# A change to a kernel

A Trainium2 kernel in Tile. Each change is traced through the code before it is run; then its result is given, and at the end why.

## The inputs

From the reference program:

~~~python
D_MODEL = 1024
BATCH = 1
SEQ = 256
DEPTH = 2
N_MEM = 256
D_MIX = D_MODEL
CONV_HEADS = 4
CONV_DIM = D_MIX // 4
CONV_WIDTH = 3
REC_HEADS = 4
REC_DIM = D_MIX // 2
REC_HEAD_DIM = REC_DIM // REC_HEADS
REC_EXPAND = 128
REC_FDIM = REC_HEADS * REC_EXPAND
CHUNK = 64
POOL_DIM = D_MIX - CONV_DIM - REC_DIM
POOL_WINDOWS = (2, 4, 8, 16)
POOL_GROUP = POOL_DIM // len(POOL_WINDOWS)
D_IN = 3 * CONV_DIM + 2 * REC_FDIM + 2 * REC_DIM + POOL_DIM
CA_HEADS = 4
CA_HEAD_DIM = D_MODEL // CA_HEADS
D_FF = 2816
ALPHA = (2.0 * DEPTH) ** 0.25
BETA = (8.0 * DEPTH) ** -0.25
LN_EPS = 1e-5
RMS_EPS = 1e-6
HEAD_DIM = 64
ROPE_THETA = 10000.0
EPS = 1e-6
Q_BLOCK = 128
A_HEADS = 4
MOBA_BLOCK = 256
MOBA_TOPK = 3
B_HEADS = 8
B_KV_HEADS = 2
WINDOW = 128
C_HEADS = 4
C_HALF = HEAD_DIM // 2
N_BRANCH = 3
CONV_W = 3
A_W = A_HEADS * HEAD_DIM
B_QW = B_HEADS * HEAD_DIM
B_KVW = B_KV_HEADS * HEAD_DIM
C_W = C_HEADS * HEAD_DIM
IN_COLS = sum(IN_SIZES)
_drawn_inputs = setup_inputs
def setup_inputs(seed=0):
    out = dict(first_inputs(seed))
    for name, value in second_inputs(seed + 1).items():
        if name != "x":
            out[name + "_2"] = value
    return out
def setup_inputs(seed=0):
    import zlib
    import numpy as np
    out = dict(_drawn_inputs(seed))
    spreads = {}
    factors = {'rec_norm_g': 8.0,
     'pool_scale': 8.0,
     'attn_norm_2': 2.759,
     'qn_a_2': 8.0,
     'kn_a_2': 8.0,
     'qn_b_2': 8.0,
     'kn_b_2': 8.0,
     'sinks_2': 5.985,
     'qn_c_2': 6.21,
     'kn_c_2': 5.924,
     'lam_k1_2': 6.246,
     'subln_2': 4.83,
     'mlp_norm_2': 3.692,
     'conv_b_2': 6.39}
    for name, (base, spread) in spreads.items():
        noise = np.random.default_rng([zlib.crc32(name.encode()), seed]).standard_normal(out[name].shape)
        drawn = base * np.exp(spread * noise) if base else spread * noise
        out[name] = __import__('jax').numpy.asarray(drawn.astype(out[name].dtype))
    for name, factor in factors.items():
        out[name] = (out[name] * factor).astype(out[name].dtype)
    return out
~~~

## The kernel

This version passes the check below. Parts that the changes do not touch are left out, as marked.

~~~python
from contextlib import ExitStack
import numpy as np
import concourse.bass as bass
import concourse.tile as tile
from concourse import mybir
from concourse.masks import make_identity
F32 = mybir.dt.float32
F32R = mybir.dt.float32r
U8 = mybir.dt.uint8
AF = mybir.ActivationFunctionType
OP = mybir.AluOpType
AX = mybir.AxisListType
PSUM = bass.MemoryType.PSUM
D = 1024
DEPTH = 2
DFF = 2816
NC_FF = DFF // 256
# ... lines 18 to 22 left out
MIX_ORDER = (0, 1, 6, 7, 2, 3, 4, 5)
def _slabs(w, kts=None):
    k, n = w.shape
    kts = list(range(k // 128)) if kts is None else list(kts)
# ... lines 27 to 41 left out
    return np.concatenate(out, axis=0)
# ... lines 43 to 51 left out
def _pack(i):
# ... lines 53 to 124 left out
    def rope(dim):
        inv = 1.0 / (f(10000.0) ** (np.arange(0, dim, 2, dtype=f) / f(dim)))
        ang = np.arange(256, dtype=f)[:, None] * inv.astype(f)[None, :]
        c, s = np.cos(ang).astype(f), np.sin(ang).astype(f)
        return np.concatenate([c, c], axis=1), np.concatenate([-s, s], axis=1)
    c64, s64 = rope(64)
# ... lines 131 to 155 stand in the diff
        self.big = ctx.enter_context(tc.tile_pool(name="big", bufs=self.SLOTS))
        self.mid = ctx.enter_context(tc.tile_pool(name="mid", bufs=8))
        self.acc = ctx.enter_context(tc.tile_pool(name="acc", bufs=4, space=PSUM))
# ... lines 159 to 165 stand in the diff
        self.uses = {}
        self.nload = 0
        self.nprep = 0
# ... lines 169 to 174 stand in the diff
        return self.mid.tile([128, 256], dtype, tag="m", name=name)
# ... lines 176 to 254 stand in the diff
            cell = {}
            def out(c=c, cell=cell):
                if "p" not in cell:
                    cell["p"] = self.bank(self.acc, "lin")
                return cell["p"]
            half = len(kts) // 2
            for s in range(2):
                units = []
                for j in range(half):
                    k = s * half + j
                    b = blocks[c * (len(kts) // 2) + k // 2]
# ... lines 266 to 272 stand in the diff
        for j in range(n):
# ... lines 274 to 296 left out
    def setup(self):
        nc, ins, sm = self.nc, self.ins, self.small
        self.h = [None, None]
        self.xt = [None, None]
        for hf in range(2):
# ... lines 302 to 307 left out
        def const(key, shape, dtype=F32):
            t = sm.tile(shape, dtype, name=key)
# ... lines 310 to 319 stand in the diff
        self.nc.gpsimd.dma_start(lv[:, :768], ins["levels"])
# ... lines 321 to 355 left out
    def layer_norm(self, hf, banks, scale, gb, to_x=True, tail=None):
# ... lines 357 to 369 left out
        self.rsqrt(ve, 1)
# ... lines 371 to 383 stand in the diff
        if tail is not None:
            yield from tail(hf)
    def hidden(self, hf, ps, hts):
        nc = self.nc
# ... lines 388 to 394 stand in the diff
        hts.append(ht)
    def ffn_phase(self, hidden, finish):
        nf = NC_FF
# ... lines 398 to 402 left out
        blocks = {}
# ... lines 404 to 406 left out
        for hf in range(2):
# ... lines 408 to 415 left out
            for kind, c in order:
                bl = blocks[kind, c]
                if kind == "G":
# ... lines 419 to 423 left out
                    for s in range(2):
                        units = []
                        for j in range(4):
                            k = 4 * s + j
# ... lines 428 to 441 stand in the diff
                        for n in range(2):
                            units.append((bl[j], 512 * n, 512,
# ... lines 444 to 464 stand in the diff
        zfq, vg, zc, self.mix, self.rec = [None] * 2, [None] * 2, [None] * 2, [None] * 2, [None] * 2
        self.va, self.ka, self.pua, self.uta = None, None, None, None
        chains = {}
        def done(hf):
            def f(c, ps):
# ... lines 470 to 484 left out
                else:
                    nc.vector.tensor_tensor(zc[hf][:, 512:768], zc[hf][:, 256:512], ps[:, 0:256], OP.mult)
                    nc.scalar.activation(zc[hf][:, 768:1024], ps[:, 256:512], AF.Copy)
                    chains["c", hf] = self.spawn(self.conv_pool(hf, l, zc))
            return f
# ... lines 490 to 496 stand in the diff
        def done_out(hf):
            def f(c, ps):
                banks[hf].append(ps)
# ... lines 500 to 510 stand in the diff
    def new_mix(self, hf):
        if self.mix[hf] is None:
            self.mix[hf] = self.new_xt("mix")
        return self.mix[hf]
    def scores(self, hf, l, zfq):
# ... lines 516 to 522 stand in the diff
            nc.scalar.activation(ft[:, :512], tp, AF.Copy)
# ... lines 524 to 537 left out
                nc.tensor.matmul(out[:, 128 * j:128 * j + 128], k[:, j, :], q[:, j, :], start=True, stop=True)
# ... lines 539 to 553 stand in the diff
            nb = 64 // m
# ... lines 555 to 564 left out
            if m < 64:
# ... lines 566 to 571 stand in the diff
                for b in range(nb):
                    s0, t0 = 2 * m * b, 2 * m * b + m
# ... lines 574 to 592 stand in the diff
        for j in range(4):
            s = slice(128 * j, 128 * j + 128)
            nc.tensor.matmul(ps[:, s], S[:, j, :], vg[hf][:, s], start=True, stop=(hf == 0))
            if hf == 1:
                nc.tensor.matmul(ps[:, s], r["X"][:, j, :], vg[0][:, s], start=False, stop=True)
        on = self.b4("on")
# ... lines 599 to 604 left out
        for j in range(4):
# ... lines 606 to 612 stand in the diff
            kt = 2 + j
            self.split_scaled(mix[kt // 4], kt % 4, tp[:, 128 * j:128 * j + 128], self.cols1[l][:, 8 + j:9 + j])
    def conv_pool(self, hf, l, zcs):
# ... lines 616 to 622 stand in the diff
        ut = self.tiny([128, 2, 130], "ut")
# ... lines 624 to 627 left out
        self.uta = ut
# ... lines 629 to 635 left out
# ... lines 636 to 642 stand in the diff
# ... lines 643 to 646 left out
            else:
# ... lines 648 to 650 left out
# ... lines 651 to 657 stand in the diff
            for e in range(2):
                g = 2 * j + e
# ... lines 660 to 666 stand in the diff
        tok = []
        for mh in range(2):
            mm = self.b4("mem")
# ... lines 670 to 684 stand in the diff
            nc.scalar.activation(self.kT[c][:, :, 128 * mh:128 * mh + 128],
                                 tp.rearrange("p (a s) -> p a s", a=4), AF.Copy)
        def done_k(mh):
# ... lines 688 to 694 stand in the diff
                if c == 0:
                    self.v[mh] = self.b4("v")
                nc.scalar.activation(self.v[mh][:, 512 * c:512 * c + 512], ps, AF.Copy)
# ... lines 698 to 716 stand in the diff
# ... lines 717 to 723 left out
            for e in range(2):
                s = slice(256 * e, 256 * e + 256)
                nc.scalar.activation(p[:, s], ps[:, s], AF.Exp, bias=mx[:, 2 + e:3 + e], scale=1.0 / 16,
                                     accum_out=mx[:, 4 + e:5 + e])
            nc.vector.reciprocal(mx[:, 4:6], mx[:, 4:6])
# ... lines 729 to 739 stand in the diff
# ... lines 740 to 748 left out
        def done_q(hf):
            def f(c, ps):
                qt = self.b4("qt")
                nc.scalar.activation(qt[:, :512], ps, AF.Copy)
                ch[hf, c] = self.spawn(attend(hf, c, qt))
            return f
# ... lines 755 to 760 stand in the diff
        def done_o(hf):
            def f(c, ps):
                banks[hf].append(ps)
# ... lines 764 to 774 stand in the diff
        self.rope = []
        for hf in range(2):
# ... lines 777 to 779 left out
        self.cols2 = []
        for l in range(DEPTH):
            t = self.small.tile([128, 17], F32, name=f"cols2{l}")
            nc.gpsimd.dma_start(t, ins["cols2"][l])
# ... lines 784 to 790 stand in the diff
# ... lines 791 to 793 left out
        for hf in range(2):
# ... lines 795 to 817 left out
    def rms(self, hf, cols):
        nc = self.nc
        x = self.h[hf]
        xn = self.b4("xn")
        ss = self.tiny([128, 1], "xss")
        nc.scalar.activation(xn, x, AF.Square, accum_out=ss)
# ... lines 824 to 834 stand in the diff
                self.split_scaled(self.xt[hf][j], i, tp[:, 128 * i:128 * i + 128], cols[:, k:k + 1])
    def residual(self, hf, banks, cols):
# ... lines 837 to 860 left out
        for (h0, h1, tb) in tabs:
# ... lines 862 to 869 left out
    def mixer2(self, l):
# ... lines 871 to 875 left out
        ch = {}
        def tab(kind, hf, qk):
            return self.tab[kind, hf][:, :, qk, :]
        def qk_chain(hf, ps, nh, w, tabs, key, kb=False):
# ... lines 880 to 886 stand in the diff
                self.qk2[hf][tl] = self.b4("qkT")
            dst = self.qk2[hf][tl][:, o0:o0 + n]
            nc.scalar.activation(dst, tp[:, :n], AF.Copy)
# ... lines 890 to 918 left out
        for hf in range(2):
# ... lines 920 to 927 left out
            units = [(b2[k // 4], 256 * (k % 4), 256, lambda k=k, xf=xf: xf(k), out, k == 0, k == 7)
                     for k in range(8)]
            segs.append(Seg(units, None, lambda cell=cell, d=d: d(4, cell.pop("p"))))
# ... lines 931 to 946 stand in the diff
            yf = self.xget(lambda hf=hf: self.yt[hf])
            for n in range(2):
# ... lines 949 to 953 left out
                def part(brs, n=n, hf=hf, cell=cell):
                    g = self.gate[hf]
                    s = slice(512 * n, 512 * n + 512)
                    if self.mg[hf] is None:
                        self.mg[hf] = self.b4("mg")
                    mg = self.mg[hf]
                    for br in brs:
                        ps = cell.pop(br)
                        if br == 1:
                            nc.vector.tensor_tensor(mg[:, s], ps, g[1][:, s], OP.mult)
                        else:
                            nc.vector.tensor_tensor(g[br][:, s], ps, g[br][:, s], OP.mult)
# ... lines 966 to 982 stand in the diff
            def f(c, ps):
                banks[hf].append(ps)
                if c == 1:
# ... lines 986 to 998 stand in the diff
        nk = 128 * (hf + 1)
        ps = self.bank(self.wps, "as")
# ... lines 1001 to 1013 left out
    def pv(self, hf, p3, n, w, vcol):
        nc = self.nc
        nk = hf + 1
        tiles = [(i, kh) for i in range(n) for kh in range(nk)]
        pT = self.b4("pT")
        for g in range(0, len(tiles), 4):
# ... lines 1020 to 1033 stand in the diff
            self.split(yt[kt0 // 4], kt0 % 4, tp[:, 0:128 * n], n)
# ... lines 1035 to 1063 left out
    def attn_a(self, hf, ch):
        yield from self.wait(ch, [("qa", 0), ("qa", hf)])
# ... lines 1066 to 1068 left out
        on = self.k1("aon")
# ... lines 1070 to 1076 stand in the diff
    def attn_b(self, hf, ch):
        yield from self.wait(ch, [("kb", 0), ("kb", hf), ("qb", hf), ("a", hf)])
# ... lines 1079 to 1081 left out
        on = self.b4("bon")[:, :512]
        n = 4 if hf == 0 else 2
        for t0 in range(0, 4, n):
# ... lines 1085 to 1091 stand in the diff
    def attn_c(self, hf, ch):
        nc = self.nc
        yield from self.wait(ch, [("qc", 0), ("qc", hf), ("b", hf)])
# ... lines 1095 to 1097 left out
        on = self.k1("con")
        for h in range(4):
            p3 = self.group_scores(hf, [(32 * h, 32, 128 * t, 256 + 128 * t) for t in range(2)], q, ks, False)
            pv, sm = self.softmax_group(p3, 2, nk, 32 ** -0.5)
# ... lines 1102 to 1108 stand in the diff
        sq = self.k1("csq").rearrange("p (h d) -> p h d", h=4)
        ss = self.tiny([128, 4], "css")
# ... lines 1111 to 1116 left out
    def mlp(self, l, last):
        nc = self.nc
        edge = {}
        cv = self.conv2.rearrange("p (c j k) -> p c j k", c=NC_FF, j=4)
# ... lines 1121 to 1127 stand in the diff
            w = cv[:, c]
            for j in range(4):
                nc.scalar.activation(y[:, j, :], t4[:, j, :], AF.Identity, bias=w[:, j, 3:4], scale=w[:, j, 2:3])
            for j in range(4):
                for k, s in ((1, 1), (0, 2)):
                    nc.vector.scalar_tensor_tensor(y[:, j, s:], t4[:, j, :128 - s], w[:, j, k:k + 1], y[:, j, s:],
                                                   OP.mult, OP.add)
            if hf == 0:
                e = self.tiny([128, 4, 2], "edge", bufs=6)
                nc.vector.tensor_copy(e, t4[:, :, 126:128])
                edge[c] = e
            else:
                e = edge.pop(c)
                x = self.tiny([128, 4, 3], "edgx", bufs=2)
                nc.vector.tensor_tensor(x[:, :, 0:2], e, w[:, :, 0:1].to_broadcast([128, 4, 2]), OP.mult)
# ... lines 1143 to 1187 stand in the diff
def kernel(**inputs):
    import concourse.bacc as _bacc
    from concourse.bass_utils import run_bass_kernel_spmd as _run
    arrays = _pack({k: np.asarray(v) for k, v in inputs.items()})
    nc = _bacc.Bacc("TRN2", target_bir_lowering=False, num_devices=1)
    ins = {k: nc.dram_tensor(f"in_{k}_dram", a.shape, mybir.dt.from_np(a.dtype), kind="ExternalInput").ap()
           for k, a in arrays.items()}
# ... lines 1195 to 1199 left out
~~~

## The check

Each version is built for the chip and then run in the instruction-level simulator with its race detector on. The run must end, and the outputs must be finite and agree with the reference within bounds. A version can fail by a data race, a semaphore race, a deadlock, NaN or inf, wrong values, a read of memory that it has not written, or a refusal by the build. The simulator fills memory that was never written with NaN and refuses most reads of bytes that still belong to an earlier tile. Tile gives a tile its slot at its first write; tiles of one tag take their slots in the order in which the code first writes them, while other ready work may be reordered; a deadlock over slots is found when the kernel is built. The race detector takes semaphore waits and drains, with what follows from them, as order. Queue order serves between TensorE's matmuls and transposes, except in the row-tile case below; on another engine it does not order a compute instruction's write after an earlier compute instruction's read, whatever the distance. It also counts as data races, when nothing orders them, two engines on one PSUM bank and 32-partition quadrant, reads included; two matmuls from different row tiles of one tiling mode into one bank and quadrant; and two Pool instructions in which different Q7 cores both read or both write the same 16 partitions, the cores being counted from each operand's start partition. A wait on an engine's compute instruction covers its earlier compute instructions. Most reads of SBUF or PSUM bytes last written under another tensor's name are refused, padding included.

## Change 1, to the kernel above

~~~diff
--- before.py
+++ after.py
@@ -131,25 +131,57 @@
     c32, s32 = rope(32)
     a["rope"] = np.concatenate([c64, s64, c32, s32], axis=1).reshape(2, 128, 192)
     return {k: np.ascontiguousarray(v) for k, v in a.items()}
+class At(float):
+    pass
 class Chain:
-    def __init__(self, gen, ready):
-        self.gen, self.ready, self.done = gen, ready, False
-    def step(self, now):
+    def __init__(self, kern, gen):
+        self.k, self.gen, self.ready, self.done = kern, gen, kern.t, False
+    def step(self):
+        k = self.k
+        outer, k.mark = k.mark, k.t
         try:
             d = next(self.gen)
-            self.ready = max(now, self.ready) + (d or 0.0)
         except StopIteration:
-            self.done = True
+            d, self.done = None, True
+        if d is None or self.done:
+            self.ready = max(k.mark, k.t)
+        elif isinstance(d, At):
+            self.ready = max(d, k.t)
+        elif isinstance(d, float):
+            self.ready = k.t + d
+        else:
+            self.ready = max(k.t, k.when[d.tensor.name])
+        k.mark = outer
 class Seg:
-    def __init__(self, units, pre=None, post=None):
-        self.units, self.pre, self.post = units, pre, post
+    def __init__(self, units, deps=None, post=None):
+        self.units, self.deps, self.post = units, deps, post
+class Engine:
+    def __init__(self, kern, key, eng):
+        self.k, self.key, self.eng = kern, key, eng
+    def __getattr__(self, name):
+        fn = getattr(self.eng, name)
+        def call(*args, **kw):
+            r = fn(*args, **kw)
+            self.k.issued(self.key, name, [a for a in list(args) + list(kw.values()) if hasattr(a, "tensor")],
+                          kw.get("accum_out") is not None)
+            return r
+        return call
+class Engines:
+    def __init__(self, kern, nc):
+        self.tensor = Engine(kern, "pe", nc.tensor)
+        self.scalar = Engine(kern, "act", nc.scalar)
+        self.vector = Engine(kern, "dve", nc.vector)
+        self.gpsimd = Engine(kern, "pool", nc.gpsimd)
+        self.sync = Engine(kern, "sp", nc.sync)
 class Kernel:
     LAG = 3
-    UNIT = 0.65
     RAW = 4
     SLOTS = 40
+    LATENCY = {"pe": 0.25, "act": 0.25, "dve": 0.2, "pool": 0.25}
     def __init__(self, ctx, tc, ins, out, nblocks, debug=None):
-        self.tc, self.nc, self.ins, self.out = tc, tc.nc, ins, out
+        self.tc, self.ins, self.out = tc, ins, out
+        self.raw_nc = tc.nc
+        self.nc = Engines(self, tc.nc)
         self.debug = debug
         self.nblocks = nblocks
         self.small = ctx.enter_context(tc.tile_pool(name="small", bufs=1))
@@ -159,7 +191,12 @@
         self.wps = ctx.enter_context(tc.tile_pool(name="wps", bufs=2, space=PSUM))
         self.tps = ctx.enter_context(tc.tile_pool(name="tps", bufs=2, space=PSUM))
         ctx.enter_context(tc.manual_schedule())
-        self.t = 0.0
+        self.mark = 0.0
+        self.free = dict.fromkeys(("pe", "act", "dve", "pool", "sp", "dma"), 0.0)
+        self.when = {}
+        self.read = {}
+        self.psum = {}
+        self.banks = {}
         self.chains = []
         self.raw = {}
         self.blk = {}
@@ -169,6 +206,10 @@
         self.live = 0
         self.ring = 12
         self.nblk = 0
+        self.used = 0
+        self.half = ([], [])
+        self.pos = [0, 0]
+        self.todo = None
     def b4(self, name, dtype=F32):
         return self.big.tile([128, 1024], dtype, tag="b", name=name)
     def k1(self, name, dtype=F32):
@@ -176,79 +217,183 @@
     def tiny(self, shape, name, bufs=2, dtype=F32):
         return self.small.tile(shape, dtype, tag=name, name=name, bufs=bufs)
     def bank(self, pool, name):
-        return pool.tile([128, 512], F32, tag="p", name=name)
+        t = pool.tile([128, 512], F32, tag="p", name=name)
+        used = self.banks.setdefault(id(pool), [])
+        n = 4 if pool is self.acc else 2
+        self.psum[t.tensor.name] = self.when[t.tensor.name] = \
+            self.psum[used[-n]] if len(used) >= n else 0.0
+        used.append(t.tensor.name)
+        return t
+    @property
+    def t(self):
+        return self.free["pe"]
+    @t.setter
+    def t(self, v):
+        self.free["pe"] = v
+    def issued(self, key, name, aps, accum):
+        names = [a.tensor.name for a in aps]
+        start = self.free[key]
+        if name == "dma_start":
+            start = max(self.free["dma"], self.t, self.when.get(names[1], 0.0))
+            size = 4e-6 * float(np.prod(aps[0].shape))
+            self.free["dma"] = start + size / 0.33
+            end = start + 2.0 + size / 0.33
+            self.when[names[0]] = end
+            return
+        for n in names:
+            start = max(start, self.when.get(n, 0.0))
+        start = max(start, self.read.get(names[0], 0.0))
+        size = max(int(np.prod(a.shape[1:])) for a in aps)
+        ptr = sum(1 for a in aps[1:] if int(np.prod(a.shape[1:])) == 1) if size > 1 else 0
+        if key == "pe":
+            n = int(np.prod(aps[2].shape[1:])) if name == "matmul" else 256
+            if name == "matmul" and aps[1].dtype == F32:
+                n *= 4
+            dur = 0.0026 + n / 2400.0
+        elif key == "act":
+            dur = (size + 80) / 1200.0 + 0.093 * (ptr + accum)
+        elif key == "dve":
+            fast = name in ("tensor_scalar", "tensor_copy") and names[1] not in self.psum
+            cyc = size * (0.5 if fast else 8.0 if name == "reciprocal" else 1.0)
+            dur = (cyc + 68 + 62 * ptr) / 960.0
+        else:
+            dur = 0.7
+        end = start + dur
+        self.free[key] = end
+        for n in names[1:]:
+            self.read[n] = max(end, self.read.get(n, 0.0))
+        end += self.LATENCY[key]
+        self.when[names[0]] = max(end, self.when.get(names[0], 0.0))
+        for n in names:
+            if n in self.psum:
+                self.psum[n] = max(self.psum[n], end)
+        self.mark = max(self.mark, end)
     def load_more(self):
         while self.nload < min(self.nblocks, self.nprep + self.RAW):
             n = self.nload
             self.raw[n] = self.b4("raw")
             self.nc.sync.dma_start(self.raw[n], self.ins["w_stream"][n])
             self.nload += 1
+    def prep_one(self):
+        nc = self.nc
+        n = self.nprep
+        self.load_more()
+        hi, lo = self.b4("wh", F32R), self.b4("wl", F32R)
+        raw = self.raw.pop(n)
+        for e in ("act", "dve"):
+            self.free[e] = max(self.free[e], self.t - 1.0)
+        mark = self.mark
+        nc.scalar.activation(hi, raw, AF.Copy)
+        nc.vector.tensor_tensor(lo, raw, hi.bitcast(F32), OP.subtract)
+        self.mark = mark
+        self.blk[n] = (hi, lo)
+        self.nprep += 1
+        self.live += 1
+        self.load_more()
     def prep_more(self):
-        nc = self.nc
         while self.nprep < self.nblocks and self.live < self.ring:
-            n = self.nprep
-            self.load_more()
-            hi, lo = self.b4("wh", F32R), self.b4("wl", F32R)
-            raw = self.raw.pop(n)
-            nc.scalar.activation(hi, raw, AF.Copy)
-            nc.vector.tensor_tensor(lo, raw, hi.bitcast(F32), OP.subtract)
-            self.blk[n] = (hi, lo)
-            self.nprep += 1
-            self.live += 1
-            self.load_more()
+            spare = self.nprep - self.used
+            if spare >= 3 and self.free["dve"] > self.t + 0.3:
+                break
+            self.prep_one()
     def take(self, k):
         b = list(range(self.nblk, self.nblk + k))
         self.nblk += k
         return b
-    def spawn(self, gen, delay=0.0):
-        c = Chain(gen, self.t + delay)
+    def spawn(self, gen):
+        c = Chain(self, gen)
         self.chains.append(c)
         return c
     def pump(self):
-        for c in list(self.chains):
-            while not c.done and c.ready <= self.t:
-                c.step(self.t)
-            if c.done and c in self.chains:
-                self.chains.remove(c)
-    def need(self, c):
-        while c is not None and not c.done:
-            self.t = max(self.t, c.ready)
-            self.pump()
-    def run(self, seg):
-        nc = self.nc
-        if seg.pre:
-            seg.pre()
+        again = True
+        while again:
+            again = False
+            for c in list(self.chains):
+                while not c.done and c.ready <= self.t:
+                    c.step()
+                    again = True
+                if c.done and c in self.chains:
+                    self.chains.remove(c)
+        self.prep_more()
+    def idle(self, until=None):
+        nxt = [c.ready for c in self.chains]
+        if until is not None:
+            nxt.append(until)
+        assert nxt, "nothing left to wait for"
+        self.t = max(self.t + 0.01, min(nxt))
+        self.pump()
+    def finish(self, c):
+        while not c.done:
+            self.idle()
+    def run(self, hf, seg):
+        nc = self.nc
         last = {}
         for i, u in enumerate(seg.units):
             last[u[0]] = i
         for i, (b, off, n, xf, out, start, stop) in enumerate(seg.units):
-            self.prep_more()
-            assert b in self.blk, (b, self.nprep, self.live)
+            while b not in self.blk:
+                assert self.live < self.ring, (b, self.nprep, self.live)
+                self.prep_one()
+            self.used = max(self.used, b + 1)
             hi, lo = self.blk[b]
             xh, xl = xf()
             o = out()
             nc.tensor.matmul(o, xh, hi[:, off:off + n], start=start, stop=False)
             nc.tensor.matmul(o, xl, hi[:, off:off + n], start=False, stop=False)
             nc.tensor.matmul(o, xh, lo[:, off:off + n], start=False, stop=stop)
-            self.t += self.UNIT * n / 512.0
             if last[b] == i:
                 self.uses[b] = self.uses.get(b, 0) + 1
                 if self.uses[b] == 2:
                     del self.blk[b]
                     self.live -= 1
-                    self.prep_more()
             if seg.post and i == len(seg.units) - 1:
                 seg.post()
             self.pump()
     def phase(self, a, b):
-        n = len(a)
-        assert len(b) == n
-        for i in range(n + self.LAG):
-            if i < n:
-                self.run(a[i])
-            if 0 <= i - self.LAG < n:
-                self.run(b[i - self.LAG])
-    def linear(self, xf, nchunk, blocks, done, pre=None, kts=range(8), start_bank=None):
+        assert len(a) == len(b)
+        self.half[0].extend(a)
+        self.half[1].extend(b)
+    def peek(self, hf):
+        while self.pos[hf] >= len(self.half[hf]):
+            if self.todo is None or hf == 1:
+                return None
+            if next(self.todo, None) is None:
+                self.todo = None
+        return self.half[hf][self.pos[hf]]
+    def startable(self, hf, seg):
+        end = 0.0
+        for c in (seg.deps() if seg.deps else ()):
+            if c is None or not c.done:
+                return None
+            end = max(end, c.ready)
+        need = max(u[0] for u in seg.units) + 1 - self.nprep
+        if need > 0 and self.live + need > self.ring:
+            return None
+        return end
+    def main(self, program):
+        self.todo = program
+        while True:
+            self.pump()
+            a, b = self.peek(0), self.peek(1)
+            if a is None and b is None:
+                break
+            lag = self.pos[0] - self.pos[1]
+            ta = self.startable(0, a) if a is not None else None
+            tb = self.startable(1, b) if b is not None and lag > 0 else None
+            now = self.t + 0.05
+            ra, rb = ta is not None and ta <= now, tb is not None and tb <= now
+            if ra and (lag < self.LAG + 1 or not rb):
+                hf = 0
+            elif rb:
+                hf = 1
+            else:
+                known = [x for x in (ta, tb) if x is not None]
+                self.idle(min(known) if known else None)
+                continue
+            seg = (a, b)[hf]
+            self.pos[hf] += 1
+            self.run(hf, seg)
+    def linear(self, xf, nchunk, blocks, done, deps=None, kts=range(8)):
         segs = []
         kts = list(kts)
         for c in range(nchunk):
@@ -266,7 +411,7 @@
                     units.append((b, 512 * (k % 2), 512, lambda k=k: xf(kts[k]), out,
                                   k == 0, k == len(kts) - 1))
                 post = (lambda c=c, cell=cell: done(c, cell.pop("p"))) if s else None
-                segs.append(Seg(units, pre if (c == 0 and s == 0) else None, post))
+                segs.append(Seg(units, deps if (c == 0 and s == 0) else None, post))
         return segs
     def transposes(self, src, n, k=None):
         tp = self.bank(self.tps, "tp")
@@ -310,10 +455,12 @@
             nc.gpsimd.dma_start(t, ins[key])
             return t
         self.const = const
-        for hf in range(2):
+        def x_in(hf):
+            yield self.h[hf]
             self.xt[hf] = self.new_xt("x")
             for q in range(2):
                 self.to_xt(self.h[hf], self.xt[hf], q)
+        self.next = {hf: self.spawn(x_in(hf)) for hf in range(2)}
     def consts1(self):
         ins = self.ins
         lv = self.b4("lv")
@@ -371,13 +518,16 @@
         if to_x:
             self.xt[hf] = self.new_xt("x")
         self.h[hf] = r
+        m = []
         for j in range(2):
             s = slice(512 * j, 512 * j + 512)
             nc.vector.tensor_scalar(r[:, s], r[:, s], mv[:, 0:1], ve, OP.subtract, OP.mult)
             nc.vector.tensor_tensor(r[:, s], r[:, s], g[:, s], OP.mult)
             nc.vector.tensor_tensor(r[:, s], r[:, s], b[:, s], OP.add)
-            yield 5.0 if j == 0 else 2.0
-            if to_x:
+            m.append(At(self.mark))
+        if to_x:
+            for j in range(2):
+                yield m[j]
                 self.to_xt(r, self.xt[hf], j)
         if self.debug is not None:
             self.debug(self, hf, r)
@@ -388,7 +538,7 @@
         sg, hid = self.k1("sg"), self.k1("hid")
         nc.scalar.activation(sg, ps[:, 0:256], AF.Silu)
         nc.vector.tensor_tensor(hid, sg, ps[:, 256:512], OP.mult)
-        yield 1.5
+        yield None
         tp = self.transposes(lambda j: hid[:, 128 * j:128 * j + 128], 2)
         ht = self.tiny([128, 2, 2, 128], "ht", bufs=6, dtype=F32R)
         self.split(ht, 0, tp[:, 0:256], 2)
@@ -428,14 +578,14 @@
                             units.append((bl[k // 2], 512 * (k % 2), 512,
                                           lambda k=k, hf=hf: self.xget(lambda: self.xt[hf])(k),
                                           out, k == 0, k == 7))
-                        pre = post = None
+                        deps = post = None
                         if c == 0 and s == 0:
-                            pre = lambda hf=hf: self.ready(hf)
+                            deps = lambda hf=hf: self.ready(hf)
                         if s:
                             def post(hf=hf, c=c, cell=cell, hc=hc, hts=hts):
                                 hts[c] = []
                                 hc[c] = self.spawn(hidden(hf, cell.pop("p"), hts[c], c))
-                        segs.append(Seg(units, pre, post))
+                        segs.append(Seg(units, deps, post))
                 else:
                     units = []
                     for j in range(2):
@@ -444,21 +594,22 @@
                                           lambda j=j, c=c, hts=hts: (hts[c][0][:, 0, j, :], hts[c][0][:, 1, j, :]),
                                           lambda n=n, acc=acc: acc(n),
                                           c == 0 and j == 0, c == nf - 1 and j == 1))
-                    pre = lambda c=c, hc=hc: self.need(hc[c])
+                    deps = lambda c=c, hc=hc: [hc.get(c)]
                     post = None
                     if c == nf - 1:
                         def post(hf=hf, accs=accs):
                             finish(hf, [accs.pop(0), accs.pop(1)])
-                    segs.append(Seg(units, pre, post))
+                    segs.append(Seg(units, deps, post))
             both.append(segs)
         self.phase(*both)
+        yield True
     def ready(self, hf):
-        self.need(self.next.get(hf))
+        return [self.next[hf]]
     def ffn(self, idx, tail=None, to_x=True):
         gb = self.load_gb(idx)
         def finish(hf, banks):
             self.next[hf] = self.spawn(self.layer_norm(hf, banks, 2.0, gb, to_x, tail))
-        self.ffn_phase(lambda hf, ps, hts, c: self.hidden(hf, ps, hts), finish)
+        yield from self.ffn_phase(lambda hf, ps, hts, c: self.hidden(hf, ps, hts), finish)
     def mixer(self, l):
         nc = self.nc
         self.load_pool(l)
@@ -490,7 +641,8 @@
         bl = self.take(24)
         self.phase(*[self.linear(self.xget(lambda hf=hf: self.xt[hf]), 6, bl, done(hf),
                                  lambda hf=hf: self.ready(hf)) for hf in range(2)])
-        self.mem_kv(l)
+        yield True
+        yield from self.mem_kv(l)
         gb = self.load_gb(4 * l + 1)
         bl = self.take(8)
         banks = [[], []]
@@ -500,11 +652,11 @@
                 if c == 1:
                     self.next[hf] = self.spawn(self.layer_norm(hf, banks[hf], 1.0, gb))
             return f
-        def pre(hf):
-            for k in ("s", "c", "r"):
-                self.need(chains[k, hf])
+        def deps(hf):
+            return [chains.get((k, hf)) for k in ("c", "r")]
         self.phase(*[self.linear(self.xget(lambda hf=hf: self.mix[hf]), 2, bl, done_out(hf),
-                                 lambda hf=hf: pre(hf), kts=MIX_ORDER) for hf in range(2)])
+                                 lambda hf=hf: deps(hf), kts=MIX_ORDER) for hf in range(2)])
+        yield True
     def load_pool(self, l):
         self.wpool = self.tiny([64, 4, 128], "wpool", bufs=1)
         self.nc.gpsimd.dma_start(self.wpool, self.ins["pool_w"][l])
@@ -516,7 +668,7 @@
         nc = self.nc
         def v4(t, o):
             return t[:, o:o + 512].rearrange("p (h t) -> p h t", h=4)
-        yield 1.0
+        yield zfq
         tp = self.transposes(lambda j: zfq[:, 128 * j:128 * j + 128], 4)
         qk, ft, sa = self.b4("qk"), self.b4("ft"), self.b4("sa")
         if l == 0:
@@ -539,15 +691,16 @@
         def keep(ps, lev):
             mk = self.levels[:, 128 * lev:128 * lev + 128][:, None, :].to_broadcast([128, 4, 128])
             nc.vector.copy_predicated(S, mk, ps.rearrange("p (h t) -> p h t", h=4))
-        yield 2.0
+        yield None
         ps = self.bank(self.wps, "lev")
         product(ps)
         nc.vector.tensor_tensor(qk[:, :512], qk[:, :512], ft[:, :512], OP.mult)
+        at = At(self.mark)
         keep(ps, 0)
         T, off = ft[:, :512], 512
         m = 1
         while m <= 64:
-            yield 1.2
+            yield at
             ps = self.bank(self.wps, "lev")
             p4 = ps.rearrange("p (h t) -> p h t", h=4)
             product(ps)
@@ -566,6 +719,7 @@
                 T2 = ft[:, off:off + nbk]
                 nc.vector.tensor_tensor(T2, tv[:, :, 0], tv[:, :, 1], OP.mult)
                 T, off = T2, off + nbk
+            at = At(self.mark)
             if m <= 16:
                 keep(ps, 1 + LEVELS.index(m))
             else:
@@ -574,19 +728,18 @@
                     nc.scalar.activation(S[s0:s0 + m, :, t0:t0 + m], p4[s0:s0 + m, :, t0:t0 + m], AF.Copy)
             m *= 2
         self.rec[hf] = {"S": S, "q": q, "k": k}
-        yield 1.0
         if hf == 1:
+            yield at
             ps = self.bank(self.wps, "lev")
             ka = self.rec[0]["k"]
             for j in range(4):
                 nc.tensor.matmul(ps[:, 128 * j:128 * j + 128], ka[:, j, :], q[:, j, :], start=True, stop=True)
             nc.scalar.activation(sa[:, 512:], ps, AF.Copy)
             self.rec[hf]["X"] = v4(sa, 512)
-            yield 1.0
     def recur(self, hf, l, chains, vg):
         nc = self.nc
-        while not chains["s", hf].done:
-            yield 0.3
+        yield from self.wait(chains, [("s", hf)])
+        yield vg[hf]
         r = self.rec[hf]
         S = r["S"]
         ps = self.bank(self.wps, "o")
@@ -606,7 +759,7 @@
             s = slice(128 * j, 128 * j + 128)
             nc.vector.scalar_tensor_tensor(on[:, s], ps[:, s], ss[:, j:j + 1], vg[hf][:, 512 + 128 * j:640 + 128 * j],
                                            OP.mult, OP.mult)
-        yield 4.5
+        yield None
         tp = self.transposes(lambda j: on[:, 128 * j:128 * j + 128], 4)
         mix = self.new_mix(hf)
         for j in range(4):
@@ -616,7 +769,9 @@
         nc = self.nc
         zc = zcs[hf]
         cw = self.cols1[l]
-        yield 1.0
+        yield zc
+        while hf == 1 and self.uta is None:
+            yield 0.3
         mix = self.new_mix(hf)
         src = [zc[:, 512:640], zc[:, 640:768], zc[:, 0:128], zc[:, 128:256]]
         tp = self.transposes(lambda j: src[j], 4)
@@ -636,7 +791,6 @@
         nc.vector.tensor_tensor(y, y, tp[:, 256:512].rearrange("p (a t) -> p a t", a=2), OP.mult)
         nc.scalar.activation(mix[0][:, 0, 0:2, :], y, AF.Copy)
         nc.vector.tensor_tensor(mix[0][:, 1, 0:2, :], y, mix[0][:, 0, 0:2, :].bitcast(F32), OP.subtract)
-        yield 0.0
         ps = self.bank(self.wps, "pool")
         for g in range(4):
             u = zc[:, 768 + 64 * g:832 + 64 * g]
@@ -651,7 +805,7 @@
                 nc.tensor.matmul(o[:, 16:128], u, bd[:, 16:128], start=True, stop=True)
         pl = self.tiny([64, 512], "pl", bufs=1)
         nc.scalar.activation(pl, ps[0:64, :], AF.Copy)
-        yield 1.2
+        yield None
         ps = self.bank(self.wps, "pool2")
         for j in range(2):
             o = ps[:, 128 * j:128 * j + 128]
@@ -660,7 +814,6 @@
                 nc.tensor.matmul(o, self.wpool[:, g, :], pl[:, 128 * g:128 * g + 128], start=(e == 0), stop=(e == 1))
         for j in range(2):
             self.split_scaled(mix[1], 2 + j, ps[:, 128 * j:128 * j + 128], cw[:, 6 + j:7 + j])
-        yield 1.0
     def mem_kv(self, l):
         nc = self.nc
         mt = [None, None]
@@ -670,15 +823,16 @@
             nc.gpsimd.dma_start(mm, self.ins["mem"][mh])
             tok.append(mm)
         self.kT = [None, None]
+        kch = self.kch = {}
         self.v = [None, None]
         def mem_in(mh):
             mt[mh] = self.new_xt("memt")
+            yield tok[mh]
             for q in range(2):
                 self.to_xt(tok[mh], mt[mh], q)
-                yield 0.5
         mc = [self.spawn(mem_in(mh)) for mh in range(2)]
         def k_chain(mh, c, kt):
-            yield 1.0
+            yield kt
             tp = self.transposes(lambda j: kt[:, 128 * j:128 * j + 128], 4)
             if self.kT[c] is None:
                 self.kT[c] = self.b4("kT").rearrange("p (a s) -> p a s", a=4)
@@ -688,7 +842,7 @@
             def f(c, ps):
                 kt = self.b4("ktok")
                 nc.scalar.activation(kt[:, :512], ps, AF.Copy)
-                self.spawn(k_chain(mh, c, kt))
+                kch[mh, c] = self.spawn(k_chain(mh, c, kt))
             return f
         def done_v(mh):
             def f(c, ps):
@@ -698,19 +852,24 @@
             return f
         bl = self.take(8)
         self.phase(*[self.linear(self.xget(lambda mh=mh: mt[mh]), 2, bl, done_k(mh),
-                                 lambda mh=mh: self.need(mc[mh])) for mh in range(2)])
+                                 lambda mh=mh: [mc[mh]]) for mh in range(2)])
+        yield True
         bl = self.take(8)
         self.phase(*[self.linear(self.xget(lambda mh=mh: mt[mh]), 2, bl, done_v(mh)) for mh in range(2)])
+        yield True
     def cross(self, l):
         nc = self.nc
         self.ot = [None, None]
         ch = {}
+        kch = self.kch
         def attend(hf, c, qt):
-            yield 1.0
+            yield qt
             tp = self.transposes(lambda j: qt[:, 128 * j:128 * j + 128], 4)
             qT = qt[:, 512:]
             nc.scalar.activation(qT, tp, AF.Copy)
-            yield 1.2
+            yield None
+            while not all(k in kch and kch[k].done and kch[k].ready <= self.t for k in ((0, c), (1, c))):
+                yield 0.3
             ps = self.bank(self.wps, "sc")
             for e in range(2):
                 for d in range(2):
@@ -729,11 +888,11 @@
             for e in range(2):
                 s = slice(256 * e, 256 * e + 256)
                 nc.vector.tensor_scalar(p[:, s], p[:, s], mx[:, 4 + e:5 + e], None, OP.mult)
-            yield 4.5
+            yield None
             tp = self.transposes(lambda j: p[:, 128 * j:128 * j + 128], 4)
             pT = p[:, 512:]
             nc.scalar.activation(pT, tp, AF.Copy)
-            yield 1.2
+            yield None
             ps = self.bank(self.wps, "po")
             for e in range(2):
                 for d in range(2):
@@ -755,6 +914,7 @@
         bl = self.take(8)
         self.phase(*[self.linear(self.xget(lambda hf=hf: self.xt[hf]), 2, bl, done_q(hf),
                                  lambda hf=hf: self.ready(hf)) for hf in range(2)])
+        yield True
         gb = self.load_gb(4 * l + 2)
         bl = self.take(8)
         banks = [[], []]
@@ -764,11 +924,9 @@
                 if c == 1:
                     self.next[hf] = self.spawn(self.layer_norm(hf, banks[hf], 1.0, gb))
             return f
-        def pre(hf):
-            for c in range(2):
-                self.need(ch[hf, c])
         self.phase(*[self.linear(self.xget(lambda hf=hf: self.ot[hf]), 2, bl, done_o(hf),
-                                 lambda hf=hf: pre(hf)) for hf in range(2)])
+                                 lambda hf=hf: [ch.get((hf, c)) for c in range(2)]) for hf in range(2)])
+        yield True
     def consts2(self):
         nc, ins = self.nc, self.ins
         self.amask = self.const("amask", [128, 256])
@@ -784,7 +942,7 @@
             self.cols2.append(t)
     def consts2_layer(self, l):
         nc, ins = self.nc, self.ins
-        self.conv2 = self.tiny([128, NC_FF * 16], "conv2", bufs=1)
+        self.conv2 = self.tiny([128, NC_FF * 16], "conv2", bufs=2)
         nc.gpsimd.dma_start(self.conv2, ins["conv2"][l])
         rows = self.tiny([128, 776], "rows2", bufs=1)
         src = ins["rows2"]
@@ -824,11 +982,13 @@
         nc.vector.tensor_scalar(ss, ss, 1.0 / D, 1e-6, OP.mult, OP.add)
         self.rsqrt(ss, 1)
         self.xt[hf] = self.new_xt("x")
+        m = []
         for j in range(2):
             s = slice(512 * j, 512 * j + 512)
             nc.vector.tensor_scalar(xn[:, s], x[:, s], ss, None, OP.mult)
+            m.append(At(self.mark))
         for j in range(2):
-            yield 3.5 if j == 0 else 0.5
+            yield m[j]
             tp = self.transposes(lambda i: xn[:, 512 * j + 128 * i:512 * j + 128 * i + 128], 4)
             for i in range(4):
                 k = 4 * j + i
@@ -880,7 +1040,7 @@
             o = self.b4("qkr")
             n = nh * w
             self.head_norm_rope(hf, ps, nh, w, tabs, o[:, :n])
-            yield 6.0
+            yield None
             tp = self.transposes(lambda j: o[:, 128 * j:128 * j + 128], n // 128)
             tl, o0 = {"a": (0, 0), "qb": (0, 512), "c": (1, 0), "kb": (1, 512)}[key]
             if tl not in self.qk2[hf]:
@@ -931,16 +1091,16 @@
             segs += self.linear(xf, 6, b3, lambda c, ps, d=d: d(c + 5, ps))
             both.append(segs)
         self.phase(*both)
+        yield True
         wb = self.take(8)
         self.mg = [None, None]
         mch = {}
         self.mt2 = [None, None]
         def merge_chain(hf):
-            yield 3.0
+            yield self.mg[hf]
             self.mt2[hf] = self.new_xt("mt2")
             for q in range(2):
                 self.to_xt(self.mg[hf], self.mt2[hf], q)
-                yield 0.5
         both = []
         for hf in range(2):
             segs = []
@@ -966,17 +1126,17 @@
                             nc.vector.tensor_tensor(mg[:, s], mg[:, s], g[br][:, s], OP.add)
                     if 2 in brs and n == 1:
                         mch[hf] = self.spawn(merge_chain(hf))
-                def pre(br, hf=hf):
-                    for b in br:
-                        self.need(ch[b, hf])
+                def deps(br, hf=hf):
+                    return [ch.get((b, hf)) for b in br]
                 def mk(k, br, k0, k1, n=n, yf=yf, out=out):
                     return (wb[4 * n + k // 2], 512 * (k % 2), 512, lambda k=k: yf(k),
                             lambda br=br: out(br), k == k0, k == k1)
-                segs.append(Seg([mk(k, 1, 0, 3) for k in range(4)], lambda pre=pre: pre("b"), lambda part=part: part((1,))))
+                segs.append(Seg([mk(k, 1, 0, 3) for k in range(4)], lambda deps=deps: deps("b"), lambda part=part: part((1,))))
                 segs.append(Seg([mk(k, 0, 4, 5) for k in (4, 5)] + [mk(k, 2, 6, 7) for k in (6, 7)],
-                                lambda pre=pre: pre("ac"), lambda part=part: part((0, 2))))
+                                lambda deps=deps: deps("ac"), lambda part=part: part((0, 2))))
             both.append(segs)
         self.phase(*both)
+        yield True
         bl = self.take(8)
         banks = [[], []]
         def done_out(hf):
@@ -986,13 +1146,14 @@
                     self.next[hf] = self.spawn(self.residual(hf, banks[hf], self.cols2[l][:, 8:16]))
             return f
         self.phase(*[self.linear(self.xget(lambda hf=hf: self.mt2[hf]), 2, bl, done_out(hf),
-                                 lambda hf=hf: self.need(mch[hf])) for hf in range(2)])
+                                 lambda hf=hf: [mch.get(hf)]) for hf in range(2)])
+        yield True
     def new_yt(self, hf):
         if self.yt[hf] is None:
             self.yt[hf] = self.new_xt("yt")
         return self.yt[hf]
     def wait(self, ch, keys):
-        while not all(k in ch and ch[k].done for k in keys):
+        while not all(k in ch and ch[k].done and ch[k].ready <= self.t for k in keys):
             yield 0.3
     def group_scores(self, hf, heads, q, k, window):
         nc = self.nc
@@ -1020,14 +1181,14 @@
             grp = tiles[g:g + 4]
             tp = self.transposes(lambda j: p3[:, grp[j][0], 128 * grp[j][1]:128 * grp[j][1] + 128], len(grp))
             nc.scalar.activation(pT[:, 128 * g:128 * (g + len(grp))], tp[:, :128 * len(grp)], AF.Copy)
-        yield 1.2
+        yield None
         ps = self.bank(self.wps, "pvo")
         for x, (i, kh) in enumerate(tiles):
             nc.tensor.matmul(ps[:, w * i:w * i + w], pT[:, 128 * x:128 * x + 128],
                              self.v2[kh][:, vcol(i):vcol(i) + w], start=(kh == 0), stop=(kh == nk - 1))
         self.po = ps
     def y_out(self, hf, on, kt0, n, g=None):
-        yield 1.5
+        yield None
         tp = self.transposes(lambda j: on[:, 128 * j:128 * j + 128], n)
         yt = self.new_yt(hf)
         if g is None:
@@ -1070,7 +1231,7 @@
         for b in range(2):
             p3 = self.group_scores(hf, [(64 * b, 64, 128 * t, 256 + 128 * t) for t in range(2)], q, ks, False)
             pv, sm = self.softmax_group(p3, 2, nk, 0.125)
-            yield 4.5
+            yield None
             yield from self.pv(hf, pv, 2, 64, lambda i: 64 * (2 * i + b))
             self.head_out(on, self.po, [b, 2 + b], sm)
         yield from self.y_out(hf, on, 4, 2)
@@ -1085,7 +1246,7 @@
             for b in range(2):
                 p3 = self.group_scores(hf, [(64 * b, 64, 128 * t, 0) for t in range(t0, t0 + n)], q, ks, True)
                 pv, sm = self.softmax_group(p3, n, nk, 0.125, self.sinks[:, 4 * b + t0:4 * b + t0 + n])
-                yield 5.0
+                yield None
                 yield from self.pv(hf, pv, n, 64, lambda i: 256 + 64 * b)
                 self.head_out(on, self.po, [2 * t + b for t in range(t0, t0 + n)], sm)
         yield from self.y_out(hf, on, 0, 4)
@@ -1102,7 +1263,7 @@
             nc.vector.tensor_scalar(sm[:, 1:2], sm[:, 1:2], self.neglam, None, OP.mult)
             nc.vector.tensor_scalar(pv[:, 0, :], pv[:, 0, :], sm[:, 0:1], None, OP.mult)
             nc.vector.scalar_tensor_tensor(pv[:, 0, :], pv[:, 1, :], sm[:, 1:2], pv[:, 0, :], OP.mult, OP.add)
-            yield 5.0
+            yield None
             yield from self.pv(hf, pv, 1, 64, lambda i: 384 + 64 * h)
             nc.scalar.activation(on[:, 64 * h:64 * h + 64], self.po[:, :64], AF.Copy)
         v = on.rearrange("p (h d) -> p h d", h=4)
@@ -1121,7 +1282,9 @@
         def hidden(hf, ps, hts, c):
             u = self.b4("u")
             nc.scalar.activation(u[:, :512], ps, AF.Copy)
-            yield 1.0
+            yield u
+            while hf == 1 and c not in edge:
+                yield 0.3
             tp = self.transposes(lambda j: u[:, 128 * j:128 * j + 128], 4)
             t4 = tp.rearrange("p (j t) -> p j t", j=4)
             y = u[:, 512:].rearrange("p (j t) -> p j t", j=4)
@@ -1143,45 +1306,47 @@
                 nc.vector.tensor_tensor(x[:, :, 2], e[:, :, 1], w[:, :, 1], OP.mult)
                 nc.vector.tensor_tensor(y[:, :, 0:2], y[:, :, 0:2], x[:, :, 0:2], OP.add)
                 nc.vector.tensor_tensor(y[:, :, 0], y[:, :, 0], x[:, :, 2], OP.add)
+            yield None
             s = self.k1("ms").rearrange("p (j t) -> p j t", j=2)
             nc.scalar.activation(s, y[:, 0:2, :], AF.Silu)
             nc.vector.tensor_tensor(s, s, y[:, 2:4, :], OP.mult)
+            yield None
             ht = self.tiny([128, 2, 2, 128], "ht", bufs=6, dtype=F32R)
             nc.scalar.activation(ht[:, 0], s, AF.Copy)
             nc.vector.tensor_tensor(ht[:, 1], s, ht[:, 0].bitcast(F32), OP.subtract)
             hts.append(ht)
-            yield 4.0
         def finish(hf, banks):
             self.next[hf] = self.spawn(self.residual(hf, banks, None if last else self.cols2[l + 1][:, 0:8]))
-        self.ffn_phase(hidden, finish)
+        yield from self.ffn_phase(hidden, finish)
     def build(self):
-        self.next = {}
         self.load_more()
         self.setup()
         self.prep_more()
         self.consts1()
         self.lower_bound()
+        self.main(self.program())
+        for hf in range(2):
+            self.finish(self.next[hf])
+    def program(self):
         for l in range(DEPTH):
             self.ring = 12
-            self.ffn(4 * l)
+            yield from self.ffn(4 * l)
             self.ring = 8
-            self.mixer(l)
-            self.cross(l)
+            yield from self.mixer(l)
+            yield from self.cross(l)
             self.ring = 12
             if l < DEPTH - 1:
-                self.ffn(4 * l + 3)
+                yield from self.ffn(4 * l + 3)
         self.consts2()
         self.consts2_layer(0)
-        self.ffn(4 * DEPTH - 1, tail=lambda hf: self.rms(hf, self.cols2[0][:, 0:8]), to_x=False)
+        yield from self.ffn(4 * DEPTH - 1, tail=lambda hf: self.rms(hf, self.cols2[0][:, 0:8]), to_x=False)
         for l in range(DEPTH):
             self.ring = 8
-            self.mixer2(l)
+            yield from self.mixer2(l)
             self.ring = 12
-            self.mlp(l, l == DEPTH - 1)
+            yield from self.mlp(l, l == DEPTH - 1)
             if l + 1 < DEPTH:
                 self.consts2_layer(l + 1)
-        for hf in range(2):
-            self.need(self.next[hf])
 def _body(tc, ins, out, nblocks, debug=None):
     with ExitStack() as ctx:
         Kernel(ctx, tc, ins, out, nblocks, debug).build()
~~~

### Trace

1. Hunks in order.
- `Chain`, `Seg`, `Engine`, `Engines`, `At`: instruction calls go through a wrapper that keeps a clock per engine. `pre` becomes `deps`.
- `bank`: PSUM tile names are recorded. Pools are unchanged (acc 4, wps 2, tps 2).
- `prep_one`, `prep_more`, `run`, `main`, `peek`, `startable`: the fixed interleave with `LAG = 3` becomes a choice between the halves. `program` is a generator that half 0 advances.
- `setup`: the `x_in` chains fill `self.xt`.
- `layer_norm`, `hidden`, `ffn_phase`, `mixer`, `scores`, `recur`, `conv_pool`, `mem_kv`, `cross`, `rms`, `mixer2`, `pv`, `mlp`: new yield points, `deps` lists and `yield True` after each phase.
- `conv2`: bufs 1 to 2.

2. Does the clock affect the hardware? `issued` runs after `r = fn(*args, **kw)` and only writes Python values. It changes the order of instructions, while semaphores still come from Tile. A wrong estimate costs time. What order can break includes a Python value that is not yet set, or slots held too long.

3. Are the new yield operands known to `self.when`?
- `yield self.h[hf]` needs a recorded load. The lines that load it are left out.
- `yield tok[mh]` follows `nc.gpsimd.dma_start(mm, ...)` with `nc = self.nc`, which records `names[0]`.
- `yield qt`, `yield u` and `yield kt` each follow an activation into that tile.
- `yield zc` follows an activation into `zc[hf][:, 768:1024]`, and `self.mg[hf]` is written in `part`.
- `At` is tested before `float`, its base class.
These close, apart from the unseen load.

4. Are the weight blocks consistent? `take` runs as half 0 advances the program, so block numbers follow the stream. `prep_one` prepares in order. Half 1 runs only with `lag > 0`, so its segment has already been run by half 0, and `uses[b] == 2` has not yet deleted the block. In `startable`, `need > 0 and self.live + need > self.ring` returns None, so the assertion in `run` holds: for `live = 6`, `need = 2`, `ring = 8`, the two blocks fit. If `pump` prepares more between units, it does so in sequence, and the wanted block comes first. This closes.

5. How far can half 0 lead? `ra and (lag < self.LAG + 1 or not rb)` has no limit when half 1 is blocked. The limit is the ring: a `linear` segment uses two blocks, each kept until half 1 uses it, so with `ring = 8` four segments fill it. The lag is at most 4 there, once `live` has come down to 8.

6. Does half 0 read half 1's products too early? In `cross`, attention needs K and V from both memory halves.
- The per-half sequence is K 4 segments, V 4, out 4, q 4. The first attend chain of half 0 is spawned at position 14, so half 1 is at 10 or beyond and both chunks of V (position 8) are done.
- K passes through a chain, and `kch[k].done` guards (0, c) and (1, c).
- `scores` of half 1 reads `self.rec[0]["k"]` without a wait. Half 0's chain started earlier, stands earlier in the list and takes the same steps, so it should be set. This is likely, though not enforced.
- `conv_pool` of half 1 waits on `self.uta`. The removed `yield 0.0` makes the convolution and first pool part one step.

7. Are shared attributes replaced under half 1? The program runs ahead by the lag.
- `self.mix`, `self.yt`, `self.ot` and `self.kT` are reset whole phases after half 1's last use.
- `consts2_layer(l + 1)` runs when half 0 ends `mlp(l)`. Half 1 may still run hidden chains, but `cv` was captured and `conv2` now has two buffers. The `rows2` readers in `mixer2` are finished for half 1, because its gate-up segments depend on the residual.
- `gb` for the next norm is loaded while half 1 has not yet read the previous one. The tag and depth of `load_gb` are left out. If it had one buffer this would stop; the printed lines do not show it.

8. Is there a wait cycle between halves?
- Half 1's `hidden` in `mlp` waits for `edge[c]`, written by half 0's chain, which needs no half 1 result.
- Half 0's attend waits for K of half 1, whose segments need only `mc[1]`.
- Half 0 stalled by the ring leaves half 1 free to release blocks. In `idle`, the polling chains (`yield 0.3`) advance the clock.
No cycle appears.

9. PSUM banks. Each half holds at most two `acc` banks: `accs` 0 and 1, or two `lin` banks, or br 0 and 2 in `part`. Two halves give 4, the pool's size, also across a phase boundary (half 0 in ffn, half 1 in the cross output). Among printed chain code, the tps and wps banks are read before the next yield: `tp` in `mlp` is finished before its first `yield None`. For `self.po`, `head_out` follows `pv` directly in two callers and an activation in the third. The bank for the gate-up output is chosen in left-out lines.

10. Slots of tag "b", 40. With `ring = 12` the weights take 24 and raw 4, so 28.
- Steady ffn: `h` 2 and two `xt` pairs 4 give 34, with six left for `u` and the norm rows.
- Worst boundary, cross to ffn: `ring` becomes 12 when half 0 ends its output. Half 1 may still hold `ot` 2; `h` is 2, the new `xt` of half 0 is 2, giving 34. If half 1's attention is unfinished, `kT` 2, `v` 2 and a `qt` and `p` make 40. If `gb` lives in this pool, the sum passes 40.
Does that happen? Half 0's four output segments take about 4 × 4 × 3 × 0.216 = 10.4 µs of matmul time, during which half 1's attention advances, so `kT` and `v` are mostly released. Also, `spare >= 3` with a busy VectorE stops preparation. The mixer boundary, with `ring = 8`, is similar: 20 for weights and raw, then `h`, `vg`, `zc`, `qk`, `sa`, `mix` and the memory tiles come near 40. A deadlock is possible here; it does not follow from the printed lines.

11. Values and legality. Products keep their operands, dtypes and accumulation flags (`start`, `stop` unchanged). The Trainium skill's PSUM page says two groups open in one bank and quadrant would clear each other's bits; here each out tile has its own bank. `conv2` grows by 11 · 16 · 4 = 704 bytes per partition, which is small. `make_identity` and other left-out setup calls now receive an `Engines` object having only the five engines; any other attribute used there would stop the build, but those lines are not shown.

12. Correction to step 5: with `ring = 12` a linear lead could reach 6 segments, but `edge` (6) and `ht` (6) belong to ffn phases, where one chunk takes 4 + 2 blocks. The lead is then about two chunks, so `edge` stays under six.

13. Weighing. No race or wrong value follows from the printed lines, as Tile derives the waits. The main exposure is slots of tag "b" at phase boundaries, a deadlock at build, with the unseen `load_gb` next. The riskiest new access is half 0 reading `self.v` and `self.kT` of half 1, closed by the ring-limited lag of 4 and by `kch[k].done`. The forecast is a pass, with a deadlock as the likeliest failure.

Verdict before the run: it passes the check (chance of passing: 60 in 100).

### Result

The version passed the check.

## Why change 1 passed

A near version deadlocked:

~~~text
DeadlockException: Deadlock detected!
Tile conv2_13825 (needed by I-13826, InstDMACopy from kernel.py::164) is waiting for a slot of tag 'conv2' (without tag= or offset=, a tile's tag is its name) of pool 'small' (bufs=1); all of that tag's slots are held by conv2_8372.
If the tiles on a line above must be live at the same time, raise bufs= for their tag or give some of them another tag.
  line 1361, in kernel: with tile.TileContext(nc) as tc:
~~~

From that version to this one:

~~~diff
--- before.py
+++ after.py
@@ -943,5 +943,5 @@
     def consts2_layer(self, l):
         nc, ins = self.nc, self.ins
-        self.conv2 = self.tiny([128, NC_FF * 16], "conv2", bufs=1)
+        self.conv2 = self.tiny([128, NC_FF * 16], "conv2", bufs=2)
         nc.gpsimd.dma_start(self.conv2, ins["conv2"][l])
         rows = self.tiny([128, 776], "rows2", bufs=1)
~~~

`consts2_layer` is called twice in the program, with 0 and with 1 (`if l + 1 < DEPTH`, `DEPTH = 2`), so `conv2` is allocated twice. With `bufs=2` each tile has its own slot and neither waits for the other.

The weak place is the new handoff. `peek(0)` advances `self.todo` as soon as half 0 has no segment left. That runs `self.consts2_layer(l + 1)` and traces the new DMA while half 1 can still be behind in `mlp(0)`. Its `hidden` chains read the first table through the captured `cv`.

In the near version, `bufs=1`, the message has `conv2_13825`, needed by `InstDMACopy`, waiting while `conv2_8372` holds the only slot. The DMA's first write comes in the code before half 1's remaining reads of the old tile, and `tc.manual_schedule()` makes each engine issue its instructions in the order written: the `rows2` DMA stands behind this DMA on `nc.gpsimd`, and the products on `nc.vector` that fill `self.tab` need `rows2` and are written before those reads, so the slot cannot be freed in time. The message does not name those reads; the code leaves only half 1's, since half 0's last segments wait for its own hidden chains.

The earlier kernel was safe with one slot: `phase` ran both halves to the end, and `self.need(hc[c])` finished every hidden chain before `mlp` returned.

The deciding rule comes from the message and the check: a tile gets its slot at its first write, and all slots of its tag may still be held. The failing build produces no program, so nothing reaches a chip.

The trace in hindsight. The forecast was right. Step 7 decided it: half 1 may still run hidden chains when `consts2_layer(l + 1)` runs, and `conv2` has two buffers. Step 13 put the main exposure on slots of tag "b" and then on `load_gb`, and called the reads of `self.v` and `self.kT` the riskiest new access, while the near version broke on slots of `conv2`.

The pass settles, for this program, the open doubts: no slot deadlock on tag "b" (step 10), on `load_gb` (step 7) or over PSUM banks (step 9), and `self.rec[0]` is set before half 1's `scores` reads it (step 6).

Steps 3, 7, 9, 10 and 11 rested partly on left-out lines.

To carry over. When a scheduler lets one half start the next layer while the other half still reads this layer's constants, count the live tiles of every tag loaded at that boundary against its `bufs`.
